# A change to a kernel

A Trainium2 kernel in raw Bass. Each change is traced through the code before it is run; then its result is given, and at the end why.

## The inputs

From the reference program:

~~~python
D_MODEL = 1024
BATCH = 1
SEQ = 256
DEPTH = 2
CTX_LEN = 256
GRID_W = 64
RET_HEADS = 4
RET_DK = 128
RET_DV = 128
RET_W = RET_HEADS * RET_DV
RET_CHUNK = 128
NA_HEADS = 8
NA_DH = 64
NA_W = NA_HEADS * NA_DH
NA_WIN_ROWS = 8
NA_WIN_COLS = 16
NA_ROW_BLOCK = 8
GQA_HEADS = 8
GQA_KV_HEADS = 2
GQA_DH = 64
GQA_W = GQA_HEADS * GQA_DH
GQA_KV_W = GQA_KV_HEADS * GQA_DH
Q_BLOCK = 128
ROPE_THETA = 10000.0
EPS = 1e-6
N_BRANCH = 3
IN_SPLITS = (RET_W, RET_W, RET_W, RET_W, NA_W, NA_W, NA_W, NA_W, GQA_W, GQA_KV_W, GQA_KV_W, GQA_W, N_BRANCH * D_MODEL)
IN_COLS = 4 * RET_W + 4 * NA_W + 2 * GQA_W + 2 * GQA_KV_W + N_BRANCH * D_MODEL
N_MIXERS = 2
N_A = (DEPTH + 1) // 2
N_B = DEPTH // 2
D_FF = 2816
LRU_WIDTH = D_MODEL
LRU_HEADS = 16
LRU_HEAD_DIM = LRU_WIDTH // LRU_HEADS
LRU_C = 8.0
CONV_WIDTH = 4
SG_WIDTH = D_MODEL
SG_HEADS = 8
SG_HEAD_DIM = SG_WIDTH // SG_HEADS
CHUNK = 128
NORM_EPS = 1e-6
_drawn_inputs = setup_inputs
def setup_inputs(seed=0):
    out = dict(first_inputs(seed))
    for name, value in second_inputs(seed + 1).items():
        if name != "x":
            out[name + "_2"] = value
    return out
def setup_inputs(seed=0):
    import zlib
    import numpy as np
    out = dict(_drawn_inputs(seed))
    spreads = {}
    factors = {'norm_w': 2.894,
     'ret_gn_w': 5.487,
     'na_rpb': 8.0,
     'q_norm_w': 8.0,
     'k_norm_w': 8.0,
     'rec_gate_a_b_2': 60.81,
     'rec_gate_x_b_2': 32.919,
     'sg_v_norm_2': 3.601}
    for name, (base, spread) in spreads.items():
        noise = np.random.default_rng([zlib.crc32(name.encode()), seed]).standard_normal(out[name].shape)
        drawn = base * np.exp(spread * noise) if base else spread * noise
        out[name] = jnp.asarray(drawn.astype(out[name].dtype))
    for name, factor in factors.items():
        out[name] = (out[name] * factor).astype(out[name].dtype)
    return out
~~~

## The kernel

This version passes the check below. Parts that the changes do not touch are left out, as marked.

~~~python
from contextlib import ExitStack
import numpy as np
import concourse.bass as bass
from concourse import mybir
F32 = mybir.dt.float32
F32R = mybir.dt.float32r
ALU = mybir.AluOpType
ACT = mybir.ActivationFunctionType
AX_X = mybir.AxisListType.X
P = 128
D = 1024
KC = D // P
SEQ = 256
BOTH = 2 * SEQ
DEPTH = 2
GRID_W = 64
NA_HEADS = 8
DH = 64
D_FF = 2816
FC = D_FF // P
EPS = 1e-6
RAW = 6
# ... lines 23 to 37 stand in the diff
        ada = [("ada", *section, k) for section in ADA_BESIDE for k in range(KC)] if layer == 0 else []
        slots = list(ADA_SLOTS) if layer == 0 else [0] * len(ADA_SLOTS)
        def beside(tile):
            count = slots.pop(0)
            found = [tile] + ada[:count]
            del ada[:count]
            return found
        for c in range(4):
            for n, name in enumerate(("nk", "nv", "nq", "ng")):
                out.append((name, layer, c))
# ... lines 48 to 50 left out
        for q in range(4):
            out += beside(("mg", layer, KC + 2 * q)) + beside(("mg", layer, KC + 2 * q + 1))
            out.append(("w_na_o", layer, q))
        out += beside(("gk", layer, 0)) + beside(("gv", layer, 0))
        for c in range(4):
            out += [("gq", layer, c), ("gg", layer, c)]
            for q in {0: [], 1: [0], 2: [1], 3: [2, 3]}[c]:
# ... lines 58 to 64 stand in the diff
            for i in range(FC - 1):
                ffn += [("ffn_g", layer, f, i + 1), ("ffn_u", layer, f, i + 1), ("ffn_o", layer, f, i)]
            out += ffn + [("ffn_o", layer, f, FC - 1)]
            if f == 0 and layer == 0:
# ... lines 69 to 74 left out
TILES = tile_order()
NT = len(TILES)
SPLIT_TILES = [t for t, tile in enumerate(TILES) if tile[0] != "ada"]
SPLIT_NO = {t: n for n, t in enumerate(SPLIT_TILES)}
NS = len(SPLIT_TILES)
# ... lines 80 to 83 left out
def lay_out_weights(a):
    out = np.empty((NT, P, D), np.float32)
    gqa_rows = np.concatenate(GQA_COLS)
    for t, (kind, layer, *which) in enumerate(TILES):
        n = which[0]
        cols = slice(P * n, P * n + P)
        if kind == "ada":
            out[t] = a["ada_w"][layer][P * which[1]:P * which[1] + P, D * n:D * n + D]
        elif kind in ("gq", "gg"):
            out[t] = column_tile(a["w_in"][layer], IN_AT[kind] + GQA_COLS[n])
        elif kind in IN_AT:
# ... lines 95 to 97 left out
        elif kind in ("w_na_o", "w_ret_o"):
# ... lines 99 to 101 left out
        elif kind in ("ffn_g", "ffn_u"):
# ... lines 103 to 166 left out
def lay_out_bias(rpb):
    pad = np.pad(rpb, ((0, 0), (0, 0), (0, 0), (GRID_W - 16, GRID_W - 16)))
    shifted = np.stack([pad[..., GRID_W - 1 - q:2 * GRID_W - 1 - q] for q in range(GRID_W)], axis=3)
# ... lines 170 to 172 left out
class Step:
    def __init__(self, kind, n, rows=None, m_spread=None, spread=None, chunks=None, first=None, last=None,
# ... lines 175 to 179 left out
                 t_use=None, t_uses=None, tile=None, turn=None, u=None, up=None, what=None):
        self.kind, self.n = kind, n
        self.rows, self.m_spread, self.spread = rows, m_spread, spread
        self.chunks, self.first, self.last, self.units, self.how = chunks, first, last, units, how
        self.add_n, self.at, self.b, self.base = add_n, at, b, base
        self.before, self.bias, self.blocks, self.bn_at = before, bias, blocks, bn_at
        self.br, self.branch, self.c, self.cols = br, branch, c, cols
        self.dc, self.evac, self.f, self.first_half = dc, evac, f, first_half
        self.g, self.gate, self.h, self.half_n = g, gate, h, half_n
        self.hp, self.j, self.job, self.k = hp, j, job, k
        self.key_at, self.keys, self.layer, self.live = key_at, keys, layer, live
        self.m, self.m_n, self.mixer, self.norm = m, m_n, mixer, norm
        self.o_use, self.outs, self.part, self.s_use = o_use, outs, part, s_use
        self.slot, self.src, self.t = slot, src, t
        self.t_use, self.t_uses, self.tile, self.turn = t_use, t_uses, tile, turn
        self.u, self.up, self.what = u, up, what
class Schedule:
    def __init__(self):
# ... lines 198 to 201 left out
        self.split_n = AHEAD
# ... lines 203 to 208 left out
    def count(self, kind):
        n = self.counts.get(kind, 0)
        self.counts[kind] = n + 1
        return n
# ... lines 213 to 216 left out
    def add(self, kind, **fields):
        step = Step(kind=kind, n=self.count(kind), **fields)
        self.steps.append(step)
        return step
    def add_after_split(self, kind, **fields):
        step = Step(kind=kind, n=self.count(kind), **fields)
        self.lagged.append(step)
        return step
    def flush(self):
        self.steps += self.lagged
# ... lines 227 to 234 stand in the diff
            if self.background:
                self.background.pop(0)()
    def drain(self):
        if self.background:
            self.flush()
        while self.background:
            self.fill()
    def later(self, parts, add_step):
        self.due.append([parts, add_step])
    def turn_due(self):
        while self.due:
            self.due.pop(0)[1]()
    def part_done(self):
        for entry in self.due:
            entry[0] -= 1
        while self.due and self.due[0][0] <= 0:
            self.due.pop(0)[1]()
    def product(self, what, src, n, blocks=KC, parts=(3, 3, 2), **fields):
        kind = TILES[self.tile][0]
        assert kind == what, (kind, what, self.tile)
        first_half = blocks < KC and self.half == 0
        job = Step(kind="job", n=self.use("G"), tile=self.tile, src=src, cols=n, blocks=blocks, what=what,
                   first_half=first_half, half_n=self.count("half") if first_half else None, **fields)
# ... lines 258 to 260 left out
        self.flush()
        at = 0
# ... lines 263 to 272 left out
def schedule_layer(s, layer, h_norm):
# ... lines 274 to 334 left out
        after = dict(zip(units, units[1:] + [None]))
# ... lines 336 to 364 left out
        g.bias = s.add("bias", g=g)
# ... lines 366 to 371 left out
    ada = [(section, k) for section in ADA_BESIDE for k in range(KC)] if layer == 0 else []
    slots = list(ADA_SLOTS) if ada else [0] * len(ADA_SLOTS)
    def ada_tiles():
        count = slots.pop(0)
# ... lines 376 to 394 left out
        for dc in (2 * q, 2 * q + 1):
# ... lines 396 to 401 left out
        for i, dc in enumerate((2 * q, 2 * q + 1)):
# ... lines 403 to 413 left out
    def norm_job(name, g, what, n):
# ... lines 415 to 420 left out
        def spread(st):
            st.spread = s.add("head_spread", norm=st, g=g, what=what, cols=n, m=s.use("M"))
            s.later(1, lambda: rotate(st))
        def rotate(st):
            rot = s.add("rotate", norm=st, g=g, what=what, m=s.use("M"))
# ... lines 426 to 448 left out
    s.drain()
    norm = new_norm(s, live if layer == 0 else SEQ)
    for dc in range(KC):
# ... lines 452 to 457 stand in the diff
def ada_tile(s, section, k):
# ... lines 459 to 464 stand in the diff
    if k == KC - 1:
        done = s.section
        done.tile = s.tile - 1
        s.add("ada_rows", u=done)
        def turn():
            done.m = s.use("M")
            s.add("ada_turn", u=done)
        s.later(2, turn)
def new_norm(s, cols, how=None, weight=None):
    return Step("norm", s.count("norm"), cols=cols, how=how, layer=weight, units=[], chunks=[])
def rms(s, norm):
    s.flush()
    norm_mean(s, norm)
    norm_spread(s, norm)
def norm_mean(s, norm):
    norm.m, norm.rows = s.use("M"), s.count("rows")
    s.add("norm_mean", norm=norm)
def norm_spread(s, norm):
    norm.m_spread = s.use("M")
    s.add("norm_spread", norm=norm)
def square(s, norm, k, chunks, up, after_split=False):
    add = s.add_after_split if after_split else s.add
    last = k + chunks == KC
    i = len(norm.units)
    st = add("square", norm=norm, k=k, blocks=chunks, up=up, first=i == 0, last=last, slot=i % 2,
             before=norm.units[i - 2] if i >= 3 else None,
             add_n=s.count("sq_add") if i and not last else None)
    norm.units.append(st)
def follow(s, norm, q, ups, after_split=False):
    if norm.how == "h":
        for k in (2 * q, 2 * q + 1):
            add = s.add_after_split if after_split else s.add
            norm.chunks.append(add("split_x", norm=norm, k=k, up=ups[k], h=s.count("h")))
    square(s, norm, 2 * q, 2, ups[2 * q + 1], after_split)
def normed(s, norm, k):
    split = norm.how == "ada"
# ... lines 501 to 509 stand in the diff
    s.add("prescale", norm=norm, k=k)
def build_schedule():
    s = Schedule()
    norm = new_norm(s, BOTH)
    for k in range(KC):
# ... lines 515 to 529 stand in the diff
    for layer in range(DEPTH):
        norm.how, norm.layer = "ada", layer
        if layer:
            s.add("ada_scale", layer=layer)
            rms(s, norm)
        for k in range(KC):
# ... lines 536 to 543 stand in the diff
    rms(s, norm)
    before, norm = norm, new_norm(s, SEQ, "h", ("ffn1_norm", 0))
    for q in range(KC // 2):
        ups = [normed(s, before, k) for k in (2 * q, 2 * q + 1)]
        follow(s, norm, q, [None] * (2 * q) + ups)
    for layer in range(DEPTH):
        norm = schedule_ffn(s, norm, "h", ("mix_norm", layer))
        mixer = schedule_recurrent if layer == 0 else schedule_spatial
        norm = mixer(s, norm, ("ffn2_norm", layer))
        norm = schedule_ffn(s, norm, *((("h", ("ffn1_norm", 1))) if layer == 0 else ("out", ("final_norm", 0))))
# ... lines 554 to 559 left out
def schedule_ffn(s, norm, how, weight):
    norm.m, norm.rows = s.use("M"), s.count("rows")
    norm.m_spread = s.use("M")
    ffn = s.add("ffn", t=s.tile, norm=norm, job=s.uses["G"], s_use=s.uses["S"])
    s.tile += 3 * FC
    s.split_n += 3 * FC
    after = new_norm(s, SEQ, how, weight)
# ... lines 567 to 634 left out
    norm = new_norm(s, SEQ, "h", weight)
# ... lines 636 to 646 left out
def block_kernel(nc, weights, params, consts, tokens, rpb, gate_a, gate_x, spatial, spatial_b, out):
# ... lines 648 to 650 left out
    with ctx:
        def sb(name, shape, dt=F32, stack=None):
            return (stack or ctx).enter_context(nc.sbuf_tensor(name, shape, dt))
        def sem(name):
            return ctx.enter_context(nc.semaphore(name))
# ... lines 656 to 661 left out
        h_hi = sb("h_hi", [P, KC, BOTH], F32R)
        h_lo = sb("h_lo", [P, KC, BOTH], F32R)
# ... lines 664 to 666 left out
        ada = sb("ada", [P, DEPTH, 24, 2])
        ada_a = sb("ada_a", [P, KC, 2])
# ... lines 669 to 676 left out
        rstd = sb("rstd", [P, BOTH])
        scaled = sb("scaled", [P, 2, BOTH])
# ... lines 679 to 690 left out
        bias = hb("bias", [P, 2, 2, 6 * GRID_W])
# ... lines 692 to 716 left out
        ada_rows = [merge_tanh[:, 0, :], bias[:, :, :, :].rearrange("p a b c -> p (a b c)")[:, 0:BOTH]]
# ... lines 718 to 752 left out
        bank = [ctx.enter_context(nc.psum_tensor(f"bank{i}", [P, 512], F32)) for i in range(8)]
        G, S, T, O, M = bank[0:2], bank[2:4], bank[4:6], bank[6], bank[7]
        raw_landed = [sem(f"raw_landed{i}") for i in range(RAW)]
# ... lines 756 to 758 left out
        bias_landed = [sem("bias_landed0"), sem("bias_landed1")]
        hi_ready = sem("hi_ready")
        lo_ready = sem("lo_ready")
        tile_used = sem("tile_used")
# ... lines 763 to 768 left out
        m_free = sem("m_free")
        par_landed = sem("par_landed")
        con_landed = sem("con_landed")
        tok_landed = [sem(f"tok_landed{i}") for i in range(4)]
# ... lines 773 to 780 stand in the diff
        squared = sem("squared")
        sq_added = sem("sq_added")
        rstd_rows = sem("rstd_rows")
        f_ready = sem("f_ready")
        h_hi_ready = sem("h_hi_ready")
        h_lo_ready = sem("h_lo_ready")
        renormed = sem("renormed")
        a_ready = sem("a_ready")
        bias_ready = sem("bias_ready")
        biased = sem("biased")
# ... lines 791 to 847 left out
        def residual_ready(up, k):
            if up.kind == "tokens":
                return tok_landed[up.n], 16
            if up.kind in ("gated_residual", "plain_residual"):
                return evacuated(up.job)
            if up.kind == "normed":
                return renormed, k + 1
            if up.kind == "sg_gelu":
                return v_rows, up.c + 1
# ... lines 857 to 864 stand in the diff
        def rstd_of(norm):
            return scaled[:, 1, 0:SEQ] if norm.how == "v" else rstd[:, 0:norm.cols]
        def g_buf(g, which):
# ... lines 868 to 880 left out
        def gated_out(st):
            return (m_free, st.m + 1) if st.g.branch == "ret" else (o_free, st.g.o_use + 1)
        def key_blocks(u):
            return range(u.key_at // P, u.key_at // P + u.keys // P)
        Q_SCALE = {"na": DH ** -0.5, "ret": 1.0}
        K_SCALE = {"na": 1.0, "ret": float(np.float32(P) ** np.float32(-0.5))}
        DECAY = 3 * P
        ffn_bank = [M, T[0], T[1], O]
# ... lines 889 to 893 left out
        def _(sp):
# ... lines 895 to 899 left out
            with sp.Fori(0, full - 1) as r:
                for i in range(RAW):
                    sp.wait_ge(tile_used, r * RAW + (i + 1))
                    sp.dma_start(raw[:, i, :], weights[r * RAW + (RAW + i), :, :]).then_inc(raw_landed[i], 16)
            for t in range(full * RAW, NT):
                sp.wait_ge(tile_used, t - RAW + 1)
                sp.dma_start(raw[:, t % RAW, :], weights[t, :, :]).then_inc(raw_landed[t % RAW], 16)
# ... lines 907 to 912 left out
        def _(pool):
# ... lines 914 to 917 left out
            def bias_step(st):
# ... lines 919 to 922 left out
                pool.dma_start(bias[:, slot, :, :], rpb[g.layer, g.c]).then_inc(bias_landed[slot], 16)
                pool.wait_ge(con_landed, 16)
# ... lines 925 to 944 left out
            def rotate_step(st):
                pool.wait_ge(m_free, st.norm.spread.m + 1)
                pool.tensor_tensor(head_rows[:, st.n % 2, 0:SEQ], head_out[:, st.n % 2, 0:SEQ], C_("cos"), ALU.mult)\
                    .then_inc(cos_ready, 1)
            def merge_step(st):
# ... lines 950 to 953 left out
                pool.tensor_tensor(v, v, branch_sum[:, st.dc % 2, 0:st.cols], ALU.add).then_inc(added, 1)
            def row_rstd_of(m, n):
                pool.wait_ge(m_free, m + 1)
# ... lines 957 to 971 left out
            def ffn_step(st):
# ... lines 973 to 975 left out
                pool.wait_ge(m_free, st.norm.m_spread + 1)
                def scale_silu(i, r=None):
# ... lines 978 to 980 left out
                    pool.tensor_tensor(v, v, rstd[:, 0:SEQ], ALU.mult).then_inc(silu_scaled, 1)
# ... lines 982 to 990 left out
            def mixer_parameters(st):
                if st.n % 2:
                    return
                pool.wait_ge(h_lo_ready, st.norm.chunks[KC - 1].h + 1)
# ... lines 995 to 1024 left out
            for st in steps:
                if st.kind == "scores" and st.u.bias:
# ... lines 1027 to 1030 left out
        def _(act):
# ... lines 1032 to 1034 left out
            act.dma_start(con[:, :], consts).then_inc(con_landed, 16)
# ... lines 1036 to 1042 left out
            nc.scalar.activation(lam[:, 1, :], lam[:, 0, :], ACT.Exp, scale=-1.0).then_inc(set_up_act, 1)
            act.wait_ge(set_up_act, 5)
            act.wait_ge(set_up_dve, 1)
            nc.scalar.activation(lam[:, 0, :], lam[:, 1, :], ACT.Ln, bias=lam[:, 2, 0:1]).then_inc(set_up_act, 1)
            last = {"gate": None, "decay": None}
            def split_step(st):
                split(st.t, None)
            def ada_rows_step(st):
                u = st.u
                if u.n:
                    act.wait_ge(m_full, last["section"].m + 1)
                last["section"] = u
                act.wait_ge(tile_used, u.tile + 1)
                nc.scalar.activation(ada_rows[u.n >= len(ADA_FIRST)], T[u.t_use % 2][:, :], ACT.Copy)\
                    .then_inc(t_free[u.t_use % 2], 1)
            def split(t, r):
                if r is None and t >= NT:
                    return
                base, landed = (0, 0) if r is None else (r * (3 * ROUND), r * (16 * 3 * ROUND // RAW))
                act.wait_ge(raw_landed[t % RAW], landed + 16 * (t // RAW + 1))
                n = SPLIT_NO[t]
                if n >= SPLIT:
                    act.wait_ge(tile_used, base + (SPLIT_TILES[n - SPLIT] + 1))
                nc.scalar.activation(w_hi[:, n % SPLIT, :], raw[:, t % RAW, :], ACT.Copy).then_inc(hi_ready, 1)
            def square_step(st):
# ... lines 1068 to 1071 left out
                src = sg_v[:, st.k:st.k + n, :] if st.norm.how == "v" else x[:, st.k:st.k + n, 0:c]
                nc.scalar.activation(square_of(st).rearrange("p (a b) -> p a b", a=n), src, ACT.Square)\
                    .then_inc(squared, 1)
            def split_x_step(st):
                act.wait_ge(*residual_ready(st.up, st.k))
                nc.scalar.activation(h_hi[:, st.k, 0:SEQ], x[:, st.k, 0:SEQ], ACT.Copy, scale=norm_weight(st.norm, st.k))\
                    .then_inc(h_hi_ready, 1)
            def normed_step(st):
                norm, k = st.norm, st.k
                if norm.how == "out":
                    act.wait_ge(t_full, st.t_use + 1)
                    nc.scalar.activation(rows_out[:, :, P * k:P * k + P],
                                         T[st.t_use % 2][:, 0:SEQ].rearrange("p (t d) -> p t d", t=2), ACT.Copy)\
                        .then_inc(t_free[st.t_use % 2], 1)
                if norm.how != "ada":
                    return
                act.wait_ge(prescaled, KC * norm.layer + k + 1)
                act.wait_ge(a_ready, 2 * norm.layer + 2)
# ... lines 1090 to 1102 stand in the diff
                act.wait_ge(*complete(st.job))
                dst = g_buf(g, "q" if st.what == "query" else "k")
                scale = (Q_SCALE if st.what == "query" else K_SCALE)[g.branch]
                nc.scalar.activation(dst[:, 0, 0:n], G[st.job.n % 2][:, 0:n], ACT.Copy, scale=scale)\
                    .then_inc(qk_hi, 1)
            def rotate_step(st):
                dst, n = g_buf(st.g, "k" if st.what == "key" else "q"), st.norm.cols
                act.wait_ge(rot_sum, st.n + 1)
                nc.scalar.activation(dst[:, 0, 0:n], head_out[:, st.n % 2, 0:n], ACT.Copy).then_inc(rot_hi, 1)
            def value_rows_step(st):
                act.wait_ge(*complete(st.job))
                nc.scalar.activation(stage[:, :], G[st.job.n % 2][:, :], ACT.Copy).then_inc(g_free[st.job.n % 2], 1)
            def gate_step(st):
# ... lines 1116 to 1119 left out
                nc.scalar.activation(half_tanh[:, 0:st.cols], G[st.job.n % 2][:, 0:st.cols], ACT.Tanh, scale=0.5)\
                    .then_inc(th_ready, 1)
            def merge_gate_step(st):
# ... lines 1123 to 1125 left out
                nc.scalar.activation(merge_tanh[:, st.slot, 0:st.cols], G[st.job.n % 2][:, 0:st.cols], ACT.Tanh,
                                     scale=0.5).then_inc(g_free[st.job.n % 2], 1)
            def merge_step(st):
# ... lines 1129 to 1131 left out
                nc.scalar.activation(m_hi[:, st.dc, 0:st.cols], m[:, st.dc, 0:st.cols], ACT.Copy, scale=0.5)\
                    .then_inc(m_hi_ready, 1)
            def scores_step(st):
                u = st.u
                for hp in range(2):
                    act.wait_ge(max_ready, 2 * u.n + hp + 1)
                    use, i = u.s_use + hp, stat(u, hp)
                    nc.scalar.activation(probs[:, hp, 0:u.keys], S[use % 2][:, 0:u.keys], ACT.Exp,
                                         bias=row_stat[:, 0, i:i + 1], accum_out=row_stat[:, 1, i:i + 1])\
# ... lines 1141 to 1153 left out
            def decay_step(st):
# ... lines 1155 to 1158 left out
                if st.n == 0:
                    act.wait_ge(con_landed, 16)
# ... lines 1161 to 1166 left out
                nc.scalar.activation(decay_s[:, 0, :], abs_dif[:, :], ACT.Exp, scale=lg(0, f)).then_inc(decay_exp, 1)
                nc.scalar.activation(decay_s[:, 1, :], abs_dif[:, :], ACT.Exp, scale=lg(0, b)).then_inc(decay_exp, 1)
# ... lines 1169 to 1181 left out
            def ffn_step(st):
# ... lines 1183 to 1187 left out
                def hid(i, r=None):
                    cnt = 0 if r is None else r * ROUND
                    act.wait_ge(hid_ready, cnt + (FC * f + i + 1))
                    nc.scalar.activation(hid_hi[:, i % 2, :], hidden[:, i % 2, :], ACT.Copy).then_inc(hid_hi_ready, 1)
# ... lines 1192 to 1218 left out
            def rec_decay_step(st):
                act.wait_ge(gates_ready, st.c + 1)
                act.wait_ge(set_up_dve, 9)
                scale = lam[:, 0, st.c:st.c + 1]
                nc.scalar.activation(th[:, st.c, :], g_a[:, st.c, :], ACT.Tanh, scale=scale).then_inc(decays, 1)
                act.wait_ge(decays, 2 * st.c + 1)
                nc.scalar.activation(g_a[:, st.c, :], g_a[:, st.c, :], ACT.Exp, scale=scale).then_inc(decays, 1)
            def rec_root_step(st):
                act.wait_ge(root_in, st.n + 1)
                nc.scalar.activation(th[:, st.c, :], th[:, st.c, :], ACT.Sqrt, scale=-1.0).then_inc(root_out, 1)
# ... lines 1229 to 1232 left out
            def mix_split(c, n):
                act.wait_ge(mix_ready, n + 1)
                nc.scalar.activation(mix_hi[:, c, :], mix_t[:, n % 2, :], ACT.Copy).then_inc(mix_hi_ready, 1)
# ... lines 1236 to 1243 left out
            def sg_turn_step(st):
                act.wait_ge(t_full, st.t_use + 1)
                nc.scalar.activation(sg_vt[:, st.c % 2, :], T[st.t_use % 2][:, 0:SEQ], ACT.Copy)\
                    .then_inc(t_free[st.t_use % 2], 1)
# ... lines 1248 to 1261 left out
        def _(dve):
# ... lines 1263 to 1276 left out
            def split(t, r=None):
# ... lines 1278 to 1281 left out
                dve.tensor_tensor(w_lo[:, t % RAW, :], raw[:, t % RAW, :], w_hi[:, SPLIT_NO[t] % SPLIT, :].bitcast(F32),
                                  ALU.subtract).then_inc(lo_ready, 1)
            def square_step(st):
                if st.first or st.last or not adds_on_dve(st):
                    return
                dve.wait_ge(squared, st.n + 1)
                n = st.blocks * st.norm.cols
                if st.add_n:
# ... lines 1290 to 1298 stand in the diff
                dve.wait_ge(m_full, u.m + 1)
                dve.wait_ge(par_landed, 16)
                b = par[:, at:at + KC].rearrange("p (h c) -> p h c", h=2).unsqueeze(3).to_broadcast([P, 2, 4, 2])
                dst = ada[:, u.layer, KC * u.c:KC * u.c + KC, :].rearrange("p (h c) j -> p h c j", h=2)
                sums = M[:, :].rearrange("p (c q h z) -> p q h c z", c=4, q=2, h=2)
                dve.tensor_tensor(dst, sums[:, 0, :, :, 0:2], b, ALU.add).then_inc(ada_part, 1)
                dve.wait_ge(ada_part, u.n + 1)
                dve.tensor_tensor(dst, sums[:, 1, :, :, 0:2], dst, ALU.add).then_inc(m_free, 1)
# ... lines 1307 to 1309 left out
            def ada_scale_step(st):
                at = PARAM_AT["norm_w"] + KC * st.layer
                dve.wait_ge(m_free, ada_m[st.layer])
                for j in range(2):
                    dve.scalar_tensor_tensor(out=ada_a[:, :, j], in0=ada[:, st.layer, KC:2 * KC, j], scalar=1.0,
                                             in1=par[:, at:at + KC], op0=ALU.add, op1=ALU.mult).then_inc(a_ready, 1)
# ... lines 1316 to 1318 left out
            def norm_spread_step(st):
                norm = st.norm
                dve.wait_ge(m_full, norm.m_spread + 1)
                dve.tensor_copy(rstd_of(norm), M[:, 0:norm.cols]).then_inc(m_free, 1)
            def mean_rows_of(m, rows, n):
# ... lines 1324 to 1326 left out
                dve.tensor_scalar(row_mean[:, 0:n], M[:, 0:n], EPS, None, ALU.add).then_inc(m_free, 1)
            def split_x_step(st):
# ... lines 1329 to 1331 left out
                dve.scalar_tensor_tensor(out=h_lo[:, k, 0:SEQ], in0=x[:, k, 0:SEQ], scalar=norm_weight(st.norm, k),
                                         in1=h_hi[:, k, 0:SEQ].bitcast(F32), op0=ALU.mult, op1=ALU.subtract)\
                    .then_inc(h_lo_ready, 1)
            def scaled_product(st, dst, norm=None):
                if norm is not None:
                    dve.wait_ge(m_free, norm.m_spread + 1)
                dve.wait_ge(*complete(st.job))
                dve.tensor_tensor(dst, G[st.job.n % 2][:, 0:SEQ], rstd[:, 0:SEQ], ALU.mult)\
# ... lines 1340 to 1346 left out
            def normed_step(st):
                norm, k, c = st.norm, st.k, st.norm.cols
                if norm.how == "ada":
                    ada_normed(st)
                    return
                if k == 0:
                    dve.wait_ge(m_free, norm.m_spread + 1)
                if norm.how == "out":
                    if k >= 2:
                        dve.wait_ge(t_full, st.t_use - 1)
                    dve.scalar_tensor_tensor(out=scaled[:, k % 2, 0:c], in0=x[:, k, 0:c], scalar=norm_weight(norm, k),
                                             in1=rstd[:, 0:c], op0=ALU.mult, op1=ALU.mult).then_inc(f_ready, 1)
                    return
                elif norm.how == "residual":
                    dve.scalar_tensor_tensor(out=x[:, k, 0:SEQ], in0=x[:, k, 0:SEQ], scalar=norm_weight(norm, k),
                                             in1=rstd[:, 0:SEQ], op0=ALU.mult, op1=ALU.mult).then_inc(renormed, 1)
                    return
                else:
                    dve.scalar_tensor_tensor(out=sg_v[:, k, :], in0=sg_v[:, k, :], scalar=norm_weight(norm, k),
# ... lines 1366 to 1384 stand in the diff
            def gate_step(st):
                th_count[0] += 1
                dve.wait_ge(th_ready, th_count[0])
# ... lines 1388 to 1394 left out
            def merge_step(st):
# ... lines 1396 to 1400 left out
                dst = m[:, st.dc, 0:c] if st.br == 0 else branch_sum[:, st.dc % 2, 0:c]
                dve.scalar_tensor_tensor(out=dst, in0=merge_tanh[:, st.dc % 2, 0:c], scalar=1.0,
                                         in1=G[st.job.n % 2][:, 0:c], op0=ALU.add, op1=ALU.mult)\
                    .then_inc(g_free[st.job.n % 2], 1)
                if st.br == 2:
                    dve.wait_ge(m_hi_ready, st.m_n + 1)
                    dve.scalar_tensor_tensor(out=m_lo[:, st.dc, 0:c], in0=m[:, st.dc, 0:c], scalar=0.5,
                                             in1=m_hi[:, st.dc, 0:c].bitcast(F32), op0=ALU.mult,
                                             op1=ALU.subtract).then_inc(m_lo_ready, 1)
            def gated_residual_step(st):
                dve.wait_ge(*complete(st.job))
                halves = range(2 if st.cols == BOTH else 1)
                for j in halves:
                    at = slice(SEQ * j, SEQ * j + SEQ)
# ... lines 1415 to 1423 left out
            def evacuate_step(st):
# ... lines 1425 to 1427 left out
                scale = (Q_SCALE if st.what == "query" else K_SCALE)[g.branch]
# ... lines 1429 to 1431 left out
            def scores_step(st):
                u = st.u
                banks = [S[(u.s_use + hp) % 2] for hp in range(2)]
                if u.bias:
                    dve.wait_ge(bias_ready, u.g.bias.n + 1)
# ... lines 1437 to 1460 left out
            def turn_out_step(st):
# ... lines 1462 to 1470 left out
                scale = gn_half[:, 4 * g.layer + g.c:4 * g.layer + g.c + 1] if g.branch == "ret" else 0.5
# ... lines 1472 to 1477 left out
                dve.tensor_tensor(o_lo[o][:, g.c, 0:g.live], gated[:, 0:g.live],
                                  o_hi[o][:, g.c, 0:g.live].bitcast(F32), ALU.subtract).then_inc(o_lo_ready, 1)
# ... lines 1480 to 1506 left out
            def head_spread_step(st):
# ... lines 1508 to 1512 left out
                dve.scalar_tensor_tensor(out=head_out[:, norm.n % 2, 0:n], in0=head_rows[:, norm.n % 2, 0:n], scalar=w,
                                         in1=M[:, 0:n], op0=ALU.mult, op1=ALU.mult).then_inc(m_free, 1)
            def rotate_step(st):
# ... lines 1516 to 1518 left out
                dve.tensor_tensor(head_sq[:, 0:SEQ], M[:, 0:SEQ], C_("sin"), ALU.mult).then_inc(m_free, 1)
                dve.wait_ge(cos_ready, st.n + 1)
                dve.wait_ge(m_free, st.m + 1)
# ... lines 1522 to 1527 left out
            def ffn_step(st):
# ... lines 1529 to 1544 left out
                def low(i, r=None):
                    cnt = 0 if r is None else r * ROUND
                    dve.wait_ge(hid_hi_ready, cnt + (FC * f + i + 1))
                    dve.tensor_tensor(hid_lo[:, i % 2, :], hidden[:, i % 2, :], hid_hi[:, i % 2, :].bitcast(F32),
                                      ALU.subtract).then_inc(hid_lo_ready, 1)
# ... lines 1550 to 1561 left out
                dve.wait_ge(m_free, st.norm.m_spread + 1)
# ... lines 1563 to 1659 left out
        def _(pe):
# ... lines 1661 to 1667 left out
            def product_step(st):
# ... lines 1669 to 1677 left out
                for i in range(st.at, st.at + st.part):
                    if job.src == "h":
                        if job.norm:
                            pe.wait_ge(h_lo_ready, job.norm.chunks[i].h + 1)
# ... lines 1682 to 1687 left out
                    elif job.src == "mix":
# ... lines 1689 to 1698 left out
            def ada_tile_step(st):
                u, k = st.u, st.k
                if k == 0:
                    pe.wait_ge(set_up_act, 2)
                    if u.t_use >= 2:
                        pe.wait_ge(t_free[u.t_use % 2], u.t_use // 2)
                pe.wait_ge(raw_landed[st.tile % RAW], 16 * (st.tile // RAW + 1))
                for j in range(2):
                    strip = 32 * (2 * (k % 2) + j)
                    ins = nc.tensor.matmul(T[u.t_use % 2][strip:strip + 32, :], c_silu[:, k, :],
                                           raw[:, st.tile % RAW, 512 * j:512 * j + 512], start=(k < 2),
                                           stop=(k >= KC - 2), skip_group_check=True)
                    if j == 0 and k == KC - 1:
                        ins.then_inc(t_full, 1)
# ... lines 1713 to 1720 stand in the diff
                    ins = nc.tensor.transpose(M[:, P * c:P * c + P], ada_rows[u.n >= len(ADA_FIRST)][:, P * c:P * c + P],
                                              ident)
                ins.then_inc(m_full, 1)
            m_waited, mix_waited = [0], [0]
# ... lines 1725 to 1730 stand in the diff
            def norm_mean(norm):
                c, halves = norm.cols, norm.units[0].blocks
                pe.wait_ge(sq_added, norm.units[-2].add_n + 1)
                pe.wait_ge(squared, norm.units[-1].n + 1)
                squares = [v[:, c * j:c * j + c] for v in (sum_sq, square_of(norm.units[-1])) for j in range(halves)]
                if norm.m:
                    pe.wait_ge(m_free, norm.m)
                for b in range(c // P):
                    for v in squares:
                        ins = nc.tensor.matmul(M[:, b:b + 1], v[:, P * b:P * b + P], C_("ones"),
                                               start=v is squares[0], stop=v is squares[-1])
                ins.then_inc(m_full, 1)
            def norm_spread(norm):
                pe.wait_ge(rstd_rows, norm.rows + 1)
                pe.wait_ge(m_free, norm.m_spread)
                for b in range(norm.cols // P):
                    ins = nc.tensor.matmul(M[:, P * b:P * b + P], row_rstd[:, b:b + 1].to_broadcast([P, P]), ident,
                                           start=True, stop=True)
                ins.then_inc(m_full, 1)
            def normed_step(st):
                if st.norm.how != "out":
                    return
                pe.wait_ge(f_ready, st.f + 1)
                pe.wait_ge(t_free[st.t_use % 2], st.t_use // 2)
                for b in range(2):
                    ins = nc.tensor.transpose(T[st.t_use % 2][:, P * b:P * b + P],
                                              scaled[:, st.k % 2, P * b:P * b + P], ident)
                ins.then_inc(t_full, 1)
            def value_turn_step(st):
                pe.wait_ge(*evacuated(st.evac.job))
                pe.wait_ge(m_free, st.m)
# ... lines 1762 to 1793 left out
            def values_step(st):
                u = st.u
                g = u.g.kv if u.g.branch == "gqa" else u.g
                for hp in range(2):
                    pe.wait_ge(*t_out(u.t_use + hp))
                if u.first and u.g.o_use:
                    pe.wait_ge(o_free, u.g.o_use)
                pe.wait_ge(m_free, g.v_turn.m + 1)
# ... lines 1802 to 1810 left out
            def turn_out_step(st):
# ... lines 1812 to 1815 left out
                pe.wait_ge(m_free, st.m)
# ... lines 1817 to 1830 left out
            def ret_out_step(st):
                g = st.g
                pe.wait_ge(*s_out(g.last_scores.s_use))
                pe.wait_ge(m_free, g.v_turn.m + 1)
# ... lines 1835 to 1843 left out
            def head_norm_step(st):
                pe.wait_ge(*evacuated(st.job))
                pe.wait_ge(m_free, st.m)
# ... lines 1847 to 1850 left out
            def head_spread_step(st):
                pe.wait_ge(rstd_rows, st.norm.rows + 1)
                pe.wait_ge(m_free, st.m)
# ... lines 1854 to 1858 left out
            def rotate_step(st):
                pe.wait_ge(m_free, st.norm.spread.m + 1)
                pe.wait_ge(m_free, st.m)
                nc.tensor.matmul(M[:, 0:SEQ], C_("swap"), head_out[:, st.n % 2, 0:SEQ], start=True, stop=True)\
                    .then_inc(m_full, 1)
            def ffn_step(st):
                f, t0, norm = st.n, st.t, st.norm
                def up(i, which, r=None, first=False):
# ... lines 1867 to 1875 left out
                    for k in range(KC):
                        if first:
                            pe.wait_ge(h_lo_ready, norm.chunks[k].h + 1)
# ... lines 1879 to 1923 left out
            def sg_turn_step(st):
                pe.wait_ge(v_normed, st.c + 1)
                pe.wait_ge(t_free[st.t_use % 2], st.t_use // 2)
# ... lines 1927 to 1930 left out
            def sg_mix_step(st):
                pe.wait_ge(*t_out(st.turn.t_use))
# ... lines 1933 to 1946 left out
def kernel(**inputs):
# ... lines 1948 to 1963 left out
    args = [nc.dram_tensor(f"in_{n}", v.shape, F32, kind="ExternalInput").ap() for n, v in arrays.items()]
    args.append(nc.dram_tensor("out", (SEQ, D), F32, kind="ExternalOutput").ap())
# ... lines 1966 to 1968 left out
~~~

## The check

Each version is built for the chip and then run in the instruction-level simulator with its race detector on. The run must end, and the outputs must be finite and agree with the reference within bounds. A version can fail by a data race, a semaphore race, a deadlock, NaN or inf, wrong values, a read of memory that it has not written, or a refusal by the build. The simulator fills memory that was never written with NaN and refuses most reads of bytes that still belong to an earlier tile.

## Change 1, to the kernel above

~~~diff
--- before.py
+++ after.py
@@ -23,15 +23,15 @@
 SPLIT = 4
 ROUND = 4
 AHEAD = 3
-REACH = 4
 IN_AT = dict(zip(
     "rq rk rv rg nq nk nv ng gq gk gv gg mg".split(),
     np.cumsum([0, 512, 512, 512, 512, 512, 512, 512, 512, 512, 128, 128, 512]).tolist(),
 ))
 GQA_COLS = [np.r_[DH * c:DH * c + DH, DH * (c + 4):DH * (c + 4) + DH] for c in range(4)]
 ADA_FIRST = [(0, 1), (0, 0)]
-ADA_BESIDE = [(0, 2), (1, 0), (1, 1), (1, 2)]
-ADA_SLOTS = [0] * 4 + [1] * 12 + [2] * 10
+ADA_BESIDE = [(0, 2), (1, 0), (1, 1)]
+ADA_LAST = (1, 2)
+ADA_SLOTS = [0] * 4 + [2, 0] * 9 + [2, 2, 2, 0]
 def tile_order():
     out = [("ada", layer, section, k) for layer, section in ADA_FIRST for k in range(KC)]
     for layer in range(DEPTH):
@@ -58,7 +58,10 @@
                 out += [("mg", layer, 2 * q), ("mg", layer, 2 * q + 1), ("w_ret_o", layer, q)]
         for q in range(4):
             out += [("mg", layer, 2 * KC + 2 * q), ("mg", layer, 2 * KC + 2 * q + 1), ("w_gqa_o", layer, q)]
-        out += [("w_out", layer, n) for n in range(KC)]
+        for n in range(KC):
+            out.append(("w_out", layer, n))
+            if layer == 0 and n % 2:
+                out += [("ada", *ADA_LAST, k) for k in (n - 1, n)]
     for layer in range(DEPTH):
         for f in (0, 1):
             ffn = [("ffn_g", layer, f, 0), ("ffn_u", layer, f, 0)]
@@ -227,8 +230,12 @@
         self.lagged = []
     def split_ahead(self, t):
         done = t - sum(tile[0] == "ada" for tile in TILES[:t])
-        while self.split_n < min(NS, done + AHEAD + 1) and SPLIT_TILES[self.split_n] <= t + REACH:
-            self.add("split", t=SPLIT_TILES[self.split_n])
+        while self.split_n < min(NS, done + AHEAD + 1):
+            n = SPLIT_TILES[self.split_n]
+            since = sum(tile[0] != "ada" for tile in TILES[max(n - RAW + 1, 0):t])
+            if n >= RAW and not since and self.split_n > done:
+                break
+            self.add("split", t=n)
             self.split_n += 1
     def fill(self, slots=1):
         for _ in range(slots):
@@ -452,6 +459,9 @@
         job = s.product("w_out", n=live, src="m", norm=None)
         up = s.add("gated_residual", job=job, dc=dc, layer=layer, cols=live)
         square(s, norm, dc, 1, up, after_split=True)
+        if layer == 0 and dc % 2:
+            for k in (dc - 1, dc):
+                ada_tile(s, ADA_LAST, k)
     if layer == 0:
         norm.cols = BOTH
     return norm
@@ -459,6 +469,7 @@
     if k == 0:
         s.section = Step("section", s.count("section"), layer=section[0], c=section[1], t_use=s.use("T"))
     if section not in ADA_FIRST:
+        s.flush()
         s.split_ahead(s.tile)
     s.add("ada_tile", tile=s.tile, u=s.section, k=k)
     s.tile += 1
@@ -501,9 +512,7 @@
     st = s.add("normed", norm=norm, k=k, f=s.count("f") if norm.how == "out" else None,
                h=s.count("h") if split else None, t_use=s.use("T") if norm.how == "out" else None)
     if split:
-        on_act = norm.layer > 0 or k % 2 == 0
-        st.how = "act" if on_act else "dve"
-        st.at = s.count("shift_act" if on_act else "shift_dve")
+        st.at = s.count("shift") if norm.layer else None
     norm.chunks.append(st)
     return st
 def prescale(s, norm, k):
@@ -515,15 +524,15 @@
         square(s, norm, k, 1, Step("tokens", k // 2))
     for k in range(KC):
         ada_tile(s, ADA_FIRST[0], k)
+        if k == 3:
+            norm_mean(s, norm)
+        if k == 5:
+            norm_spread(s, norm)
     for k in range(KC):
         ada_tile(s, ADA_FIRST[1], k)
         if k == 1:
             s.turn_due()
             s.add("ada_scale", layer=0)
-        if k == 3:
-            norm_mean(s, norm)
-        if k == 5:
-            norm_spread(s, norm)
             for i in range(KC):
                 prescale(s, norm, i)
     s.turn_due()
@@ -536,8 +545,8 @@
             if layer:
                 for i in range(3 * k if k < 1 else k + 2, min(k + 3, KC)):
                     prescale(s, norm, i)
-            elif k in (0, 3, 5):
-                s.add("split", t=SPLIT_TILES[(0, 3, 5).index(k)])
+            elif k in (0, 3, 6):
+                s.add("split", t=SPLIT_TILES[(0, 3, 6).index(k)])
             normed(s, norm, k)
         norm = schedule_layer(s, layer, norm)
     norm.how, norm.layer = "residual", ("final_norm_w", 0)
@@ -773,8 +782,7 @@
         c_zero = sem("c_zero")
         ada_part = sem("ada_part")
         prescaled = sem("prescaled")
-        shift_act = sem("shift_act")
-        shift_dve = sem("shift_dve")
+        shifted = sem("shifted")
         set_up_dve = sem("set_up_dve")
         set_up_act = sem("set_up_act")
         set_up_pool = sem("set_up_pool")
@@ -857,8 +865,6 @@
             return ffn_added, up.n + 1
         def adds_on_dve(st):
             return st.norm.n == 0
-        def shifted(st):
-            return m[:, st.k, :] if st.how == "act" else scaled[:, st.at % 2, :]
         def square_of(st):
             n = st.blocks * st.norm.cols
             return sum_sq[:, 0:n] if st.first else square[:, st.slot, 0:n]
@@ -1090,13 +1096,16 @@
                 act.wait_ge(m_free, shift_turn[norm.layer].m + 1)
                 for j in range(2):
                     at = slice(SEQ * j, SEQ * j + SEQ)
-                    ins = nc.scalar.activation((m if st.how == "act" else h_hi)[:, k, at], m[:, k, at], ACT.Identity,
-                                               bias=ada[:, norm.layer, k, j:j + 1], scale=ada_a[:, k, j:j + 1])
-                if st.how == "dve":
+                    if norm.layer:
+                        ins = nc.scalar.activation(m[:, k, at], m[:, k, at], ACT.Identity,
+                                                   bias=ada[:, 1, k, j:j + 1], scale=ada_a[:, k, j:j + 1])
+                    else:
+                        ins = nc.scalar.activation(h_hi[:, k, at], m[:, k, at], ACT.Identity, bias=ada[:, 0, k, j:j + 1])
+                if norm.layer == 0:
                     ins.then_inc(h_hi_ready, 1)
                     return
-                ins.then_inc(shift_act, 1)
-                act.wait_ge(shift_act, st.at + 1)
+                ins.then_inc(shifted, 1)
+                act.wait_ge(shifted, st.at + 1)
                 nc.scalar.activation(h_hi[:, k, :], m[:, k, :], ACT.Copy).then_inc(h_hi_ready, 1)
             def evacuate_step(st):
                 g, n = st.g, st.job.cols
@@ -1290,9 +1299,19 @@
                     dve.wait_ge(sq_added, st.add_n)
                 dve.tensor_tensor(sum_sq[:, 0:n], sum_sq[:, 0:n], square_of(st), ALU.add).then_inc(sq_added, 1)
             def prescale_step(st):
-                if st.k == 0:
-                    dve.wait_ge(m_free, st.norm.m_spread + 1)
-                dve.tensor_tensor(m[:, st.k, :], x[:, st.k, :], rstd[:, :], ALU.mult).then_inc(prescaled, 1)
+                norm, k = st.norm, st.k
+                if k == 0:
+                    dve.wait_ge(m_free, norm.m_spread + 1)
+                    if norm.layer == 0:
+                        dve.wait_ge(a_ready, 2)
+                if norm.layer:
+                    dve.tensor_tensor(m[:, k, :], x[:, k, :], rstd[:, :], ALU.mult).then_inc(prescaled, 1)
+                    return
+                for j in range(2):
+                    at = slice(SEQ * j, SEQ * j + SEQ)
+                    ins = dve.scalar_tensor_tensor(out=m[:, k, at], in0=x[:, k, at], scalar=ada_a[:, k, j:j + 1],
+                                                   in1=rstd[:, at], op0=ALU.mult, op1=ALU.mult)
+                ins.then_inc(prescaled, 1)
             def ada_turn_step(st):
                 u = st.u
                 at = PARAM_AT["ada_b"] + 24 * u.layer + KC * u.c
@@ -1366,19 +1385,16 @@
                                              in1=rstd_of(norm), op0=ALU.mult, op1=ALU.mult).then_inc(v_normed, 1)
             def ada_normed(st):
                 k, layer = st.k, st.norm.layer
-                if st.how == "dve":
-                    if k == 1:
-                        dve.wait_ge(a_ready, 2 * layer + 2)
-                        dve.wait_ge(prescaled, KC * layer + KC)
-                    for j in range(2):
-                        at = slice(SEQ * j, SEQ * j + SEQ)
-                        ins = dve.tensor_scalar(shifted(st)[:, at], m[:, k, at], ada_a[:, k, j:j + 1],
-                                                ada[:, layer, k, j:j + 1], ALU.mult, ALU.add)
-                    ins.then_inc(shift_dve, 1)
-                    dve.wait_ge(shift_dve, st.at + 1)
                 dve.wait_ge(h_hi_ready, st.h + 1)
-                dve.tensor_tensor(h_lo[:, k, :], shifted(st), h_hi[:, k, :].bitcast(F32), ALU.subtract)\
-                    .then_inc(h_lo_ready, 1)
+                if layer:
+                    dve.tensor_tensor(h_lo[:, k, :], m[:, k, :], h_hi[:, k, :].bitcast(F32), ALU.subtract)\
+                        .then_inc(h_lo_ready, 1)
+                    return
+                for j in range(2):
+                    at = slice(SEQ * j, SEQ * j + SEQ)
+                    ins = dve.scalar_tensor_tensor(out=h_lo[:, k, at], in0=m[:, k, at], scalar=ada[:, 0, k, j:j + 1],
+                                                   in1=h_hi[:, k, at].bitcast(F32), op0=ALU.add, op1=ALU.subtract)
+                ins.then_inc(h_lo_ready, 1)
             def value_turn_step(st):
                 dve.wait_ge(m_full, st.m + 1)
                 dve.tensor_copy(g_buf(st.g, "v"), M[:, :].rearrange("p (t d) -> p t d", t=4)).then_inc(m_free, 1)
@@ -1713,8 +1729,6 @@
                 ins.then_inc(tile_used, 1)
             def ada_turn_step(st):
                 u = st.u
-                if u.n == 0:
-                    pe.wait_ge(con_landed, 16)
                 pe.wait_ge(*t_out(u.t_use))
                 pe.wait_ge(m_free, u.m)
                 for c in range(4):
@@ -1725,6 +1739,8 @@
             def m_base(job):
                 return 0 if job.tile < TILES.index(("w_out", 1, 0)) else KC
             def norm_mean_step(st):
+                if st.norm.n == 0:
+                    pe.wait_ge(con_landed, 16)
                 norm_mean(st.norm)
             def norm_spread_step(st):
                 norm_spread(st.norm)
~~~

### Trace

1. Hunks in order.
   - Constants: `REACH` goes. `ADA_BESIDE` drops (1, 2), which becomes `ADA_LAST`. `ADA_SLOTS` is rewritten.
   - `tile_order`: two `ADA_LAST` tiles follow every odd layer-0 `w_out` tile.
   - `split_ahead`: the reach test becomes a `since` test.
   - `schedule_layer` tail: calls `ada_tile(s, ADA_LAST, k)`.
   - `ada_tile`: flushes before splitting.
   - `normed`: `st.how` goes, `st.at` counts "shift".
   - `build_schedule`: first norm mean/spread move into section 0; prescales move to k == 1; early splits at 0, 3, 6.
   - Semaphores `shift_act`/`shift_dve` become `shifted`; the function `shifted` goes.
   - ACT `normed_step`, DVE `prescale_step` and `ada_normed`: layer 0 puts the scale in the prescale and the shift in the ACT/DVE pair (buffers `m`, `h_hi`, `h_lo`, `ada`, `ada_a`).
   - PE: the `con_landed` wait moves from `ada_turn_step` to `norm_mean_step`.

2. Slot counts. Old: 4 zeros + 12 + 20 = 32 tiles = 4 sections over 26 entries. New: 4 + 18 + 4 = 26 entries, sum 18 + 6 = 24 = 3 sections of 8. `ADA_LAST` gives k = (0,1), (2,3), (4,5), (6,7) at n = 1, 3, 5, 7, eight tiles. `NT` is unchanged, and the schedule emits the same order, so the assertion in `product` holds.

3. Can the new split rule deadlock ACT? Split of tile n needs raw tile n, hence tile n-6 used. The rule adds it early only if a non-ada tile lies in [n-5, t), so n-6 is older than the last product issued. With no ada tiles, n = t+3 gives [t-2, t), two products, so no break. For `w_hi`, n-4 <= done-1, a product already issued; `s.flush()` places lagged ACT work before the split in `ada_tile`. When `split_n` equals `done` the split is forced. This closes.

4. Norm moved earlier. M uses become mean 0, spread 1, section-0 turn 2, section-1 turn 3. `if norm.m:` skips the wait for 0; spread waits `m_free` 1; the turn waits 2. DVE frees in the same step order. The first reader of constants on PE is now `norm_mean`, which waits `con_landed` 16 for `norm.n == 0`, and the later transposes follow it on PE. Closed.

5. Could `ada_m[1]` now point past `ada_scale` for layer 1? Its formation is left out. In layer 0 the passing code issues `ada_scale` before section (0, 2) has run, so the value cannot be the last section of a layer; the scale reads columns `KC:2 * KC`, which is c = 1. Section (1, 1) is turned well before. Closed on that evidence.

6. Layer-0 arithmetic. `prescale_step` waits `m_free` for the spread and `a_ready` 2; two `ada_scale` instructions reach 2. It writes m = x·a·rstd in halves 0:256 and 256:512, all SBUF operands, the increment on the second. ACT waits `prescaled` k+1 and the shift turn, then writes `h_hi` = m + shift. DVE waits `h_hi_ready` st.h+1 and writes (m + shift) − h_hi. Same value as before up to rounding. k = 0, 4, 7 follow the same counts. Layer 1: `shifted` reaches 1 to 8 for `st.at` 0 to 7. Closed.

7. T bank of the last section. `s.use("T")` happens at dc = 1, after `s.drain()`, so no attention unit needs T while the section accumulates through dc = 7; ACT `ada_rows_step` frees it. Closed.

8. Where does section (1, 2) put its rows? `u.n` = 5, so `ada_rows[1]`, which is the first 512 floats of `bias`: slot 0 spans 2·384 = 768 floats, so these all lie in slot 0. ACT writes them after `tile_used` for the last ada tile, and PE transposes read them in `ada_turn`.

9. When does that `ada_turn` come? `s.later(2, turn)` counts two `part_done` calls. The k = 7 tile follows the last `w_out` product of layer 0, so no layer-0 product remains. The printed layer-1 opening adds `ada_scale`, `rms`, prescales and normeds, none of which counts parts. The turn therefore falls inside the first layer-1 product, which needs `h_lo_ready` chunks. Before the change the last section sat beside `gv`, and its turn preceded the layer-0 merges.

10. Who else writes slot 0? Pool: `pool.dma_start(bias[:, slot, :, :], rpb[g.layer, g.c])`. Layer 1 group 0 would be use 4 of the bias steps, slot 0 if slots alternate. Is that DMA held until the transposes are done? Formerly DVE did the turn, then the merges, and Pool's merges waited on DVE, so the order was inherited. Now Pool's printed work before layer 1 is the square adds and the rstd rows of the rms; both complete without the turn, since the rms is issued before it. Even if the bias step sits after a product in the list, Pool skips steps that are not its own.

11. The waits at the head of `bias_step` are left out. A slot-reuse wait on `biased` would count layer-0 score reads, long satisfied, and would not cover `ada_rows`. No hunk adds a wait for the moved section. With only such a wait, the DMA into slot 0 meets the ACT write and the PE reads of the same bytes unordered. The Trainium skill states that engines run in parallel and that unsynchronised access to the same memory is a hazard. `ada_rows_step` on ACT has no wait on `bias_landed` either.

12. Forecast: the splits, counts, banks and arithmetic close. The exposed place is `bias` slot 0, shared by the late `ADA_LAST` rows and the layer-1 bias DMA, whose former ordering came from the merges and is lost by the move. Failing that order, the race detector reports it first. The remaining doubt is the unprinted waits of `bias_step`. A data race is the forecast.

Verdict before the run: it fails with a data race (chance of passing: 37 in 100).

### Result

The version failed with a data race.

~~~text
RaceCondition: Single-core race (core 0)
WRITE(bias) without proper synchronization with prior op WRITE(bias) which is Activation instruction #378, but this WRITE is only synchronized with Activation instructions through #377. The current op is SDMA packets on SWDGE queue 0 (qPoolDynamic) engines 0,1,2,3,4,5,6,7,8,9,10,11,12,13,14,15 (#4 on engine 0).
Prior Instruction I-1556 : ACT Activation wait:S[tile_used]>=134 out=[dt.float32@bias_set:[[1536, 128], [1, 512]]] in=[dt.float32@bank5_set:[[512, 128], [1, 512]], 0, 1, 0] func=ActivationFunctionType.Copy  update:S[t_free1]++1
Current Instruction I-271 :  PL DMACopy wait:S[biased]>=12 out=[dt.float32@bias_set:[[1536, 128], [1, 768]]] in=[dt.float32@in_rpb_set+393216:[[768, 128], [1, 768]]] queue=qPoolDynamic mode=Copy oob_is_err=True cce_op=AluOpType.bypass single_packet=False ant_dge_precooked=False  update:S[bias_landed0]+=16
~~~

## Trying a fix

Steps 8 to 11 found it: ACT write I-1556, behind `tile_used` 134, puts section 5 in `bias` slot 0, while Pool DMA I-271 waits only for `biased` 12. A repair must keep section 5 out of `bias`; a wait on Pool could stall if its bias step precedes the turn.

~~~diff
--- before.py
+++ after.py
@@ -1060,5 +1060,6 @@
                 last["section"] = u
                 act.wait_ge(tile_used, u.tile + 1)
-                nc.scalar.activation(ada_rows[u.n >= len(ADA_FIRST)], T[u.t_use % 2][:, :], ACT.Copy)\
+                nc.scalar.activation(ada_rows[len(ADA_FIRST) <= u.n < len(ADA_FIRST + ADA_BESIDE)],
+                                     T[u.t_use % 2][:, :], ACT.Copy)\
                     .then_inc(t_free[u.t_use % 2], 1)
             def split(t, r):
@@ -1733,5 +1734,6 @@
                 pe.wait_ge(m_free, u.m)
                 for c in range(4):
-                    ins = nc.tensor.transpose(M[:, P * c:P * c + P], ada_rows[u.n >= len(ADA_FIRST)][:, P * c:P * c + P],
+                    rows = ada_rows[len(ADA_FIRST) <= u.n < len(ADA_FIRST + ADA_BESIDE)]
+                    ins = nc.tensor.transpose(M[:, P * c:P * c + P], rows[:, P * c:P * c + P],
                                               ident)
                 ins.then_inc(m_full, 1)
~~~

Section 5 now uses `merge_tanh[:, 0, :]`. The layer-0 merges likely finish before the `w_out` products, whose `tile_used` ACT awaits. The turn stands in an early layer-1 product, and the next merge gate waits for a later product on PE. Sections 2 to 4 keep `bias`. The risks are an unprinted use of `merge_tanh` between the layers and a second fault hidden by this one; both look small. Chance of passing: 83 in 100.

The patched version passed the check.

The run confirms that with section 5's rows in `merge_tanh` the kernel passes; the patched version was not run on a chip. The patch cures the fault: `ADA_LAST` stays late, and no wait is added. That a wait on Pool could stall, and what the next merge gate waits for, rested on left-out lines, and the run tested no Pool wait. So it was not shown that a repair "must keep section 5 out of `bias`": a wait that orders the DMA after section 5's write and its reads would also answer the message, if it does not stall. The change's other hunks were not tested alone.

## Why change 1 failed

A buffer lent to other work needs an order between the borrower's accesses and the owner's next write; a count of the owner's own readers gives none by itself. The rule comes from the message, and the Trainium skill's overview agrees that unsynchronised access to the same memory is a real hazard.

Before the change these sections ran beside attention and merge products, and Pool's later merges likely carried the order. A chip could be harmed: rows overwritten by bias would spoil `ada`, or rows overwriting bias would spoil the scores.

The trace in hindsight. Steps 8 to 11 decided it: 5 selects `ada_rows[1]`, and the bias DMA carries no order with it. Step 10's conditional "slot 0" and step 11's guess at a `biased` wait rested on left-out lines; the message settles both, with 768 floats, an increment of `bias_landed0` and a wait for 12.

Step 9's "its turn preceded the layer-0 merges" is false: the old slots are 26 entries and place the last eight tiles in the final four, at `mg` KC + 6, `mg` KC + 7, `gk` and `gv`, after the merges of the first branch run, that of `w_na_o`, had begun. Only the merges of `w_ret_o` and `w_gqa_o` came after the turn, so step 10's "Formerly DVE did the turn, then the merges" is true of those alone.

To carry over. When a section of work that borrows another buffer's bytes is moved, check that the owner's next write is still ordered after the borrower's write and reads, directly or through other waits, since a wait counting the owner's own readers does not by itself cover them.
